# A change to a kernel

A Trainium2 kernel in raw Bass. Each change is traced through the code before it is run; then its result is given, and at the end why.

## The inputs

From the reference program:

~~~python
D_MODEL = 1024
BATCH = 1
SEQ = 512
DEPTH = 2
CHUNK = 64
N_MIXERS = 2
HEAD_DIM_GDN = 128
N_HEADS_GDN = D_MODEL // HEAD_DIM_GDN
GDN_DIM = N_HEADS_GDN * HEAD_DIM_GDN
CONV_K = 4
HEAD_DIM_FOX = 64
N_HEADS_FOX = D_MODEL // HEAD_DIM_FOX
FOX_DIM = N_HEADS_FOX * HEAD_DIM_FOX
Q_BLOCK = 128
N_GROUPS = 4
EXPERTS_PER_GROUP = 8
TOP_K = 2
D_EXPERT = D_MODEL // 4
EPS = 1e-6
kernel_name = 'hybrid_gdn_fox_hmoe_adaln'
_drawn_inputs = setup_inputs
def setup_inputs(seed: int = 0) -> dict:
    key = jax.random.key(seed)
    ks = jax.random.split(key, 24)
    nrm = lambda k, shape, s: jax.random.normal(k, shape, jnp.float32) * s
    n_a = (DEPTH + 1) // N_MIXERS
    n_b = DEPTH // N_MIXERS
    gdn_in = 4 * GDN_DIM + 2 * N_HEADS_GDN
    fox_in = 4 * FOX_DIM + N_HEADS_FOX
    dt = jnp.exp(jax.random.uniform(ks[7], (n_a, N_HEADS_GDN), jnp.float32,
                                    minval=math.log(1e-3), maxval=math.log(1e-1)))
    return {
        'x': nrm(ks[0], (BATCH, SEQ, D_MODEL), 1.0),
        'c': nrm(ks[1], (BATCH, D_MODEL), 1.0),
        'ada_w': nrm(ks[2], (DEPTH, D_MODEL, 6 * D_MODEL), 0.5 * D_MODEL ** -0.5),
        'ada_b': nrm(ks[3], (DEPTH, 6 * D_MODEL), 0.02),
        'gdn_w_in': nrm(ks[4], (n_a, D_MODEL, gdn_in), D_MODEL ** -0.5),
        'gdn_conv': nrm(ks[5], (n_a, CONV_K, 3 * GDN_DIM), CONV_K ** -0.5),
        'gdn_a_log': jnp.log(jax.random.uniform(ks[6], (n_a, N_HEADS_GDN), jnp.float32, minval=1.0, maxval=16.0)),
        'gdn_dt_bias': dt + jnp.log(-jnp.expm1(-dt)),
        'gdn_norm': 1.0 + nrm(ks[8], (n_a, HEAD_DIM_GDN), 0.02),
        'gdn_w_out': nrm(ks[9], (n_a, GDN_DIM, D_MODEL), GDN_DIM ** -0.5),
        'fox_w_in': nrm(ks[10], (n_b, D_MODEL, fox_in), D_MODEL ** -0.5),
        'fox_b_f': 3.0 + nrm(ks[11], (n_b, N_HEADS_FOX), 0.5),
        'fox_q_norm': 1.0 + nrm(ks[12], (n_b, HEAD_DIM_FOX), 0.02),
        'fox_k_norm': 1.0 + nrm(ks[13], (n_b, HEAD_DIM_FOX), 0.02),
        'fox_w_out': nrm(ks[14], (n_b, FOX_DIM, D_MODEL), FOX_DIM ** -0.5),
        'moe_w_group': nrm(ks[15], (DEPTH, D_MODEL, N_GROUPS), D_MODEL ** -0.5),
        'moe_b_group': nrm(ks[16], (DEPTH, N_GROUPS), 0.01),
        'moe_w_router': nrm(ks[17], (DEPTH, D_MODEL, N_GROUPS * EXPERTS_PER_GROUP), D_MODEL ** -0.5),
        'moe_b_router': nrm(ks[18], (DEPTH, N_GROUPS * EXPERTS_PER_GROUP), 0.01),
        'moe_w_gate_up': nrm(ks[19], (DEPTH, N_GROUPS, EXPERTS_PER_GROUP, D_MODEL, 2 * D_EXPERT), D_MODEL ** -0.5),
        'moe_w_down': nrm(ks[20], (DEPTH, N_GROUPS, EXPERTS_PER_GROUP, D_EXPERT, D_MODEL), D_EXPERT ** -0.5),
        'final_norm': 1.0 + nrm(ks[21], (D_MODEL,), 0.02),
    }
def setup_inputs(seed=0):
    import zlib
    import numpy as np
    out = dict(_drawn_inputs(seed))
    spreads = {}
    factors = {'gdn_norm': 6.449,
     'fox_b_f': 21.624,
     'fox_q_norm': 33.433,
     'fox_k_norm': 30.823,
     'moe_b_group': 30.096,
     'moe_b_router': 26.563,
     'final_norm': 7.515}
    for name, (base, spread) in spreads.items():
        noise = np.random.default_rng([zlib.crc32(name.encode()), seed]).standard_normal(out[name].shape)
        drawn = base * np.exp(spread * noise) if base else spread * noise
        out[name] = __import__('jax').numpy.asarray(drawn.astype(out[name].dtype))
    for name, factor in factors.items():
        out[name] = (out[name] * factor).astype(out[name].dtype)
    return out
~~~

## The kernel

This version passes the check below. Parts that the changes do not touch are left out, as marked.

~~~python
from contextlib import ExitStack
import numpy as np
import concourse.bass as bass
from concourse import mybir
F32 = mybir.dt.float32
F32R = mybir.dt.float32r
I32 = mybir.dt.int32
ALU = mybir.AluOpType
ACT = mybir.ActivationFunctionType
AX_X = mybir.AxisListType.X
P = 128
T, D = 512, 1024
NT, KD = T // P, D // P
H = 8
NG, EPG = 4, 8
NE = NG * EPG
# ... lines 17 to 26 left out
WO = 3 * NT
# ... lines 28 to 30 left out
MORE = 16
PAIRS = 7
FIRST = 4
# ... lines 34 to 53 left out
ITEMS, RANK_AT, BASE, CAP = expert_plan()
NI, NP = len(ITEMS), len(RANK_AT)
# ... lines 56 to 60 left out
class Link:
    def __init__(self, eng, sem, passed=None):
        self.eng, self.sem, self.base, self.k, self.passed = eng, sem, 0, 0, passed
    def __call__(self, ins):
        self.k += 1
        ins.then_inc(self.sem, 1)
# ... lines 67 to 80 left out
def build(nc, x, rows, ada_w, ada_b, gdn_w, gdn_ab, gdn_a_log, gdn_dt_bias, gdn_w_out,
          fox_w, fox_f, fox_b_f, fox_w_out, moe_rout_w, moe_rout_b, moe_w_gate_up, moe_w_down, final_norm, out):
    ctx = ExitStack()
    with ctx:
        def sb(name, shape, dt=F32):
            return ctx.enter_context(nc.sbuf_tensor(name, shape, dt))
# ... lines 87 to 90 left out
        def sem(name):
            return ctx.enter_context(nc.semaphore(name))
        def sems(name, n):
            return [sem(f"{name}{i}") for i in range(n)]
        ada_rows = nc.dram_tensor("ada_rows", (12, 4, ADA_W), F32, kind="Internal").ap()
        ada_row = lambda i: ada_rows[i:i + 1].rearrange("a j c -> a (j c)")
# ... lines 97 to 101 left out
        X = sb("X", [P, NT, D])
# ... lines 103 to 114 left out
        ident = sb("ident", [P, P])
        ones = sb("ones", [P, P])
        upto = sb("upto", [P, P])
        before = sb("before", [P, P])
# ... lines 119 to 123 left out
        cact = sb("cact", [P, KD])
        nega = sb("nega", [P, H])
        dtb = sb("dtb", [P, H])
# ... lines 127 to 132 stand in the diff
        iota_i = sb("iota_i", [P, NE], I32)
        iota_e = sb("iota_e", [P, NE])
        iota_r = sb("iota_r", [P, P])
# ... lines 136 to 141 left out
        rstd = sb("rstd", [P, NT])
# ... lines 143 to 145 left out
        jump = sb("jump", [P, FIRST])
        AR = 33 * 512
        arena = sb("arena", [P, AR])
# ... lines 149 to 186 left out
        S = cv(P)
# ... lines 188 to 221 left out
        lg = cv(NT, NG + NE)
        gm, gz, gp, m1, m2, e21, w1, w2 = (cv(NT) for _ in range(8))
        geq, gidx = cv(NT, NG), cv(NT, NG)
        el, oh1, oh2, tmp32 = (cv(NT, NE) for _ in range(4))
        both = cv((NT + 1) * NE)
        oh_first = cv(2 * NT, FIRST)
# ... lines 228 to 231 left out
        slot_p, past, over_p, pos_n, pos_b, pos_m = (cv(2 * NT) for _ in range(6))
        rank_p = cv(2 * NT)
        plan_p = cv(2 * NT, 3)
        reach = cv(2 * NT, NI + 1)
        slot_f = cv(NI + MORE)
        slot_t = cv(NI + MORE)
        slot_i = cv(NI + MORE, dt=I32)
        slot_g = cv(NI + MORE, dt=I32)
        cnt, key, key_f, rank_e, cnt_r, over_r, over_n, before_n, more_at = (cv(NE) for _ in range(9))
        busiest, busy_e = cv(FIRST), cv(FIRST)
        order_f = cv(NP)
        order_i = cv(NP, dt=I32)
        item_f = cv(MORE)
        item_i = cv(MORE, dt=I32)
# ... lines 246 to 250 left out
        down_w = [Dr[:, 0, :], Dr[:, 1, :], hT_rows[:, 0:2048], hT_rows[:, 2048:4096]]
        Y = [arena[:, a:a + NT * D].rearrange("p (n d) -> p n d", n=NT) for a in (0, 8 * D)]
        PS = [ctx.enter_context(nc.psum_tensor(f"PS{i}", [P, 512], F32)) for i in range(8)]
# ... lines 254 to 260 stand in the diff
        ada_in = sems("ada_in", 2)
        ada_first = sems("ada_first", ADA_FIRST // 2)
        ada_part, first_rows_ok = sem("ada_part"), sem("first_rows_ok")
# ... lines 264 to 272 left out
        n_rs, n_h, n_tr, n_ta, n_tb = sem("n_rs"), sem("n_h"), sem("n_tr"), sem("n_ta"), sem("n_tb")
# ... lines 274 to 290 left out
        wo_ps, wo_ok, y1_ok = sem("wo_ps"), sem("wo_ok"), sem("y1_ok")
# ... lines 292 to 297 left out
        r_ps, r_e, r_both, r_rank, r_pos, idx_ok = (sem(n) for n in ("r_ps", "r_e", "r_both", "r_rank", "r_pos", "idx_ok"))
        hr_out = sems("hr_out", 2)
        y_in = ada_first
        slots_ps = sem("slots_ps")
# ... lines 302 to 311 left out
        block = ctx.enter_context(nc.Block())
        t4 = lambda ap: ap.rearrange("p (n j) -> p n j", n=NT)
        over = lambda ap: ap.unsqueeze(2).to_broadcast([P, NT, P])
# ... lines 315 to 322 stand in the diff
                load(ada_bias[0:97:32, item % 2, :], ada_b[item], s)
            def section_loads(w, h, slot, s):
                load(Wr[:, slot].rearrange("p k n -> p (k n)"), w[ds(h, 1)].rearrange("a p n -> p (a n)"), s)
            load(rows_in[:], rows, small_in)
            load(X[:], x.rearrange("a (n p) d -> p (a n) d", p=P), x_in)
            load(abW[:], gdn_ab, small_in)
# ... lines 329 to 331 left out
            for a in range(ADA_FIRST):
                load(first_item(a), ada_w[a // 4, a % 4], ada_first[a // 2])
                if a == 3:
                    section_loads(gdn_w, 0, 0, mix_w[0])
            load(nega[:], gdn_a_log[0].partition_broadcast(P), small2_in)
            load(dtb[:], gdn_dt_bias[0].partition_broadcast(P), small2_in)
            load(bfb[:], fox_b_f[0].partition_broadcast(P), small2_in)
            load(fW[:], fox_f, small2_in)
            load(routB[:], moe_rout_b.partition_broadcast(P), small2_in)
            load(routW[:], moe_rout_w, small2_in)
            sp.wait_ge(ada_ps, 2)
            section_loads(gdn_w, 1, 1, mix_w[1])
            def expert_load(i, e, slot):
                load(Wr[:, slot].rearrange("p k n -> p (k n)"), moe_w_gate_up[i, ds(e, 1)].rearrange("a p n -> p (a n)"), moe_w[slot])
            def down_load(i, e, slot):
                load(down_w[slot], moe_w_down[i, ds(e, 1)].rearrange("a p n -> p (a n)"), moe_d[slot])
# ... lines 348 to 365 left out
            def out_load(w, nh, slot, s):
                load(Wr[:, slot].rearrange("p k n -> p (k n)"), w[nh], s)
            def after_projection(layer):
                sp.wait_ge((proj_ps, fpj_ps)[layer], 4 * H)
                out_load((gdn_w_out, fox_w_out)[layer], 1, 1, mix_w[1])
                if layer == 0:
                    load(X[:], x.rearrange("a (n p) d -> p (a n) d", p=P), x_in)
                else:
                    sp.wait_ge(x_out, 16 * NT)
                    load(X[:], x_rows.rearrange("(n p) d -> p n d", p=P), x_in)
                for e in range(2):
                    expert_load(layer, e, e + 2)
# ... lines 378 to 389 left out
            def sublayer_rows(layer):
                for s in range(2):
                    if layer == 0:
# ... lines 393 to 398 stand in the diff
                else:
                    sp.wait_ge(n_h, 12)
                load(shiftB[:], ada_row(layer * 6 + 3)[0].partition_broadcast(P), bc_in)
                load(scaleB[:], ada_row(layer * 6 + 4)[0].partition_broadcast(P), bc_in)
            def experts(i):
                m = M
                B = i * NI
# ... lines 406 to 411 left out
                for n in range(NT):
                    sp.wait_ge(n_h, 4 * (2 * i + 1) + n + 1)
                    load(h_rows[i][n * P:n * P + P, :], hrow[n % 2], hr_out[n % 2])
# ... lines 415 to 417 left out
                sp.wait_ge(wo_ok, i * WO + 2 * NT)
                load(gateB[:], ada_row(i * 6 + 5)[0].partition_broadcast(P), gate_in)
                sp.wait_ge(r_ps, i + 1)
                for e in range(2, FIRST):
# ... lines 422 to 425 left out
                for s in range(NI):
                    for p in range(FIRST, NP):
# ... lines 428 to 431 left out
                    for p in range(FIRST, NP):
# ... lines 433 to 445 left out
                sp.wait_ge(m["gu_ps"], B + NI)
# ... lines 447 to 484 left out
            for n in range(NT):
                sp.wait_ge(wo_ok, 2 * NT + n + 1)
# ... lines 487 to 506 left out
            load(shiftB[:], final_norm.partition_broadcast(P), bc_in)
            combine_load(1)
            for n in range(NT):
                sp.wait_ge(fin_ok, n + 1)
                load(out[0, n * P:n * P + P, :], X[:, n, :], x_out)
            sp.wait_ge(x_out, 2 * 16 * NT)
        @block.tensor
        def _(pe):
            pairs = [0, 0]
            mm = nc.tensor.matmul
            tr = nc.tensor.transpose
            def tile(ap, n):
                return ap[:, n * P:n * P + P]
            def norm_transposes(phase, n):
                pe.wait_ge(n_h, 4 * phase + n + 1)
                if n >= 2:
                    hT_ready(phase, n - 2)
                for k in range(KD):
                    last = tr(PS[2 + 2 * (n % 2) + k // 4][:, (k % 4) * P:(k % 4) * P + P],
                              hrow[n % 2][:, k * P:k * P + P], ident[:])
                last.then_inc(n_tr, 1)
            def hT_ready(phase, n):
                pe.wait_ge(n_ta, 4 * phase + n + 1)
                pe.wait_ge(n_tb, 4 * phase + n + 1)
# ... lines 531 to 536 stand in the diff
                return last
            pe.wait_ge(consts, 3)
            pe.wait_ge(small_in, 16 * 4)
            tr(PS[0][:, 0:P], rows_in[:], ident[:]).then_inc(cols_ps, 1)
            def quarters(bank, w, q):
                for kk in range(2):
                    for j in range(4):
                        last = mm(bank[32 * j:32 * j + 32, 0:ADA_W], cact[:, 2 * q + kk:2 * q + kk + 1].to_broadcast([P, 32]),
# ... lines 545 to 548 left out
            for a in range(ADA_FIRST):
# ... lines 550 to 552 left out
                if a in (1, 3):
                    norm_transposes(0, a - 1)
                    norm_transposes(0, a)
            pe.wait_ge(first_rows_ok, 2)
            for i in range(2):
                for kk in range(2):
                    at = (2 * i + kk) * 4
                    last = mm(PS[1][:, at:at + 4], ada_acc[:, i, kk * P:kk * P + P], ident[:, 0:P:32], start=True, stop=True)
            last.then_inc(ada_ps, 1)
            for k in range(KD):
                pe.wait_ge(h_mod, k + 1)
                for n in range(NT):
                    last = mm(PS[6][:, n * 2 * H:(n + 1) * 2 * H], tile(hT[:, k, :], n), abW[:, k, :],
                              start=(k == 0 and n == 0), stop=(k == KD - 1 and n == NT - 1))
                last.then_inc(ab_ps, 1)
            def mm3(out_ap, a_hi, a_lo, b_hi, b_lo, k):
                mm(out_ap, a_hi, b_hi, start=(k == 0), stop=False)
                mm(out_ap, a_hi, b_lo, start=False, stop=False)
# ... lines 571 to 591 left out
            mm(PS[5][:, 32:64], ones[:], la, start=True, stop=True).then_inc(decay_ps, 1)
# ... lines 593 to 618 left out
            def delta(d, fill, par, more=True):
# ... lines 620 to 690 left out
                mm(PS[6][:], ones[:], osq, start=True, stop=True).then_inc(sso_ps, 1)
            def out_part(layer, w_sem, ready, fills):
                def fill(a, b):
                    for f in range(2 * (KD - 1) * a // fills, 2 * (KD - 1) * b // fills):
                        u, k = f // (KD - 1), f % (KD - 1)
                        if f == 0:
                            pe.wait_ge(ready, H - 2)
                            pe.wait_ge(w_sem[0], (layer + 1) * MIX_W)
                            out_banks_free(layer, 1)
                        if f == KD - 1:
                            out_banks_free(layer, 0)
                        if f == KD - 2:
                            pe.wait_ge(ready, H - 1)
                        mm(PS[u][:], tile(OT[:, k, :], u), Wr[:, 0, k, :], start=(k == 0), stop=False)
                return fill
            def out_banks_free(layer, less):
                pe.wait_ge(ev_pj if layer == 0 else fev, 4 * H - less)
# ... lines 708 to 713 left out
                step(j * 2 + 2, 0)
                step(j * 2 + 3, 1)
            step(6, 0)
# ... lines 717 to 722 stand in the diff
                    pe.wait_ge(w_sem[nh], (layer + 1) * MIX_W)
                    for n in range(NT):
                        u = nh * NT + n
                        if u >= 2:
                            pe.wait_ge(wo_ok, base + u - 1)
# ... lines 728 to 739 stand in the diff
                pe.wait_ge(r_both, 2 * i + 1)
                mm(PS[5][:, 0:(NT + 1) * NE], before[:], both, start=True, stop=False)
                for a in range(NT):
                    last = mm(PS[5][:, (a + 1) * NE:(NT + 1) * NE], ones[:],
# ... lines 744 to 750 stand in the diff
                slot_products(1, 0, FIRST, oh_first)
                def turn_rows(rows, bank):
                    for k in range(4):
                        last = tr(tile(PS[bank], k), rows[:, k * P:k * P + P], ident[:])
                    return last
                def gate_up_parts(out_bank, rows_t, w):
                    for k in range(KD):
                        at = rows_t[:, k % 4, C * (k // 4):C * (k // 4) + C]
                        for g in range(2):
                            last = mm(out_bank[C * g:C * g + C, 0:DE], at, w[:, k, g * DE:g * DE + DE], start=(k == 0), stop=(k == KD - 1))
                    return last
                def down_parts(out_bank, act_t, w):
                    for k in range(2):
                        for g in range(2):
                            last = mm(out_bank[C * g:C * g + C, :], act_t[:, C * k:C * k + C],
                                      w[:, k * D + g * 512:k * D + g * 512 + 512], start=(k == 0), stop=(k == 1))
                    return last
                def gate_up_two(out_bank, rows_t, ws):
                    for k in range(KD):
                        for g in range(2):
                            for b in range(2):
                                at = C * (k // 4) + 32 * b
                                last = mm(out_bank[C * g + 32 * b:C * g + 32 * b + 32, 0:DE], rows_t[:, k % 4, at:at + 32],
                                          ws[b][:, k, g * DE:g * DE + DE], start=(k == 0), stop=(k == KD - 1))
                    return last
                def down_two(out_bank, act_t, ws):
                    for k in range(2):
                        for g in range(2):
                            for b in range(2):
                                at = C * k + 32 * b
                                last = mm(out_bank[C * g + 32 * b:C * g + 32 * b + 32, :], act_t[:, at:at + 32],
# ... lines 782 to 799 left out
                def turn_act(e):
                    pe.wait_ge(m["ac"], B + e + 1)
                    tr(tile(PS[4], 0), ac[e % 2], ident[:]).then_inc(m["at_ps"], 1)
# ... lines 803 to 832 left out
                pe.wait_ge(m["yo"], B + NI)
                if i == 0:
                    pe.sem_inc(more_pe, 8)
                with pe.If(n_p > 0):
                    with pe.Fori(0, n_p) as j:
# ... lines 838 to 845 left out
                        for u in range(2):
                            pe.wait_ge(more_dve, jj * 4 + (u + 3))
                            tr(tile(PS[4], 0), ac[u], ident[:]).then_inc(more_pe, 1)
# ... lines 849 to 860 left out
            narrow(2, [NT - 1], fW, 2 * H).then_inc(decay_ps, 1)
# ... lines 862 to 881 left out
            def attend(p, fill):
                pe.wait_ge(fev, p * 4 + 2)
                mm(PS[7][:], halves[:], sqr[0], start=True, stop=True).then_inc(fs_ps, 1)
                mm(PS[5][:], halves[:], sqr[1], start=True, stop=True).then_inc(fs_ps, 1)
# ... lines 886 to 938 left out
        def _(act):
            pairs = [0, 0]
            A = nc.scalar.activation
            link = Link(act, act_link)
            eps_ap, one_ap = eps_c[:, 0:1], eps_c[:, 1:2]
            def cp(dst, src):
                return nc.scalar.copy(dst, src)
            def log_exp_tables():
                nc.scalar.preload_act_table_set("natural_log_exp_and_others")
            def rsqrt(dst, src, scale, bias, tmp=None):
                tmp = dst if tmp is None else tmp
                link(A(tmp, src, ACT.Ln, bias=eps_ap[0:dst.shape[0]], scale=scale))
                return A(dst, tmp, ACT.Exp, bias=bias, scale=-0.5)
# ... lines 952 to 966 left out
            def rstd_tile(phase, n):
                link(A(sq_junk, X[:, n, :], ACT.Square, accum_out=ss[:, n:n + 1]))
                rsqrt(rstd[:, n:n + 1], ss[:, n:n + 1], 1.0 / D, 0.0, ss[:, n:n + 1]).then_inc(n_rs, 1)
            def norm(phase):
                for n in range(NT):
                    if phase in (2, 4):
                        if n == 0:
                            scaled_rows(phase, 0)
# ... lines 975 to 982 stand in the diff
            def take_tile(phase, n):
                act.wait_ge(n_tr, 4 * phase + n + 1)
                cp(hT[:, 0:4, n * P:n * P + P], PS[2 + 2 * (n % 2)][:].rearrange("p (k j) -> p k j", k=4)).then_inc(n_ta, 1)
# ... lines 986 to 992 stand in the diff
            for n in range(NT):
                rstd_tile(0, n)
                if n > 0:
                    take_tile(0, n - 1)
            take_tile(0, NT - 1)
# ... lines 998 to 1021 left out
            def delta(d, s, take, par, w_n=None):
                act.wait_ge(k_ps, d + 1)
                for n in range(NT):
                    ins = A(aT[:, n * P:n * P + P], PS[3][:, n * P:n * P + P], ACT.Square, accum_out=ssk[:, n:n + 1])
# ... lines 1026 to 1103 left out
            def experts(i):
# ... lines 1105 to 1149 left out
                for u in range(2):
                    act.wait_ge(m["y"][u], 8 * B + 16 * (NI // 2))
# ... lines 1152 to 1176 left out
            def take_pair(p, m):
                act.wait_ge(fpj_ps, p * 4 + (m + 1))
                if m < 2:
# ... lines 1180 to 1182 left out
                    ins = cp(qkr[m], PS[m][:])
                elif m == 2:
                    after(act, vt_ps, p)
                    ins = cp(vT, PS[0][:])
                else:
                    after(act, sgt_ok, p)
                    ins = A(eg, PS[1][:], ACT.Exp, scale=-1.0)
                ins.then_inc(fev, 1)
# ... lines 1191 to 1241 left out
        def _(dve):
            pairs = [0, 0]
            TT, TS, STT = nc.vector.tensor_tensor, nc.vector.tensor_scalar, nc.vector.scalar_tensor_tensor
            link = Link(dve, dve_link)
            cpv = nc.vector.tensor_copy
            dve.wait_ge(cols_ps, 1)
            cpv(cols[:], PS[0][:, 0:P]).then_inc(cols_ok, 1)
# ... lines 1249 to 1253 left out
            link(TT(xi, xi, xj, ALU.bitwise_xor))
            TS(negtri[:], upto[:], -1.0, -NEG, ALU.add, ALU.mult)
            for l in range(LEVELS):
# ... lines 1257 to 1272 stand in the diff
                dve.wait_ge(n_tr, 4 * phase + n + 1)
                cpv(hT[:, 4:8, n * P:n * P + P], PS[3 + 2 * (n % 2)][:].rearrange("p (k j) -> p k j", k=4)).then_inc(n_tb, 1)
            for n in range(NT):
                dve.wait_ge(n_rs, n + 1)
                if n >= 2:
                    dve.wait_ge(n_tr, n - 1)
                TS(hrow[n % 2], X[:, n, :], rstd[:, n:n + 1], None, ALU.mult).then_inc(n_h, 1)
                if n > 0:
                    take_tile(0, n - 1)
            take_tile(0, NT - 1)
# ... lines 1283 to 1288 left out
            cpv(of_k(modc[:, 0, :]), made[:, 0])
            link(TS(of_k(modc[:, 1, :]), made[:, 1], 1.0, None, ALU.add))
            dve.wait_ge(n_ta, NT)
            for k in range(KD):
                TS(hT[:, k, :], hT[:, k, :], modc[:, 1, k:k + 1], modc[:, 0, k:k + 1], ALU.mult, ALU.add).then_inc(h_mod, 1)
# ... lines 1294 to 1304 left out
            link(TT(hn(t_ab), ab[:, :, 0:H], dtb[:].unsqueeze(1).to_broadcast([P, NT, H]), ALU.add))
            link(TS(t_ab2, t_ab, -1.0, None, ALU.mult))
            TT(t_ab2, t_ab2, t_ab, ALU.min)
            cpv(hn(beta), ab[:, :, H:2 * H]).then_inc(decay_dve, 1)
# ... lines 1309 to 1319 left out
            TS(nbeg, nbeg, -1.0, None, ALU.mult).then_inc(decay_dve, 1)
# ... lines 1321 to 1323 left out
            def conv(s, m, taps_now=range(CONV)):
                src = cin[m % 2]
                for j in taps_now:
# ... lines 1327 to 1331 left out
                    else:
                        ins = STT(out=qkv[m], in0=src[:, j:j + T], scalar=tap, in1=qkv[m], op0=ALU.mult, op1=ALU.add)
                        if j < CONV - 1:
                            link(ins)
                        else:
                            ins.then_inc(conv_ok, 1)
            def exponents(d):
                dve.wait_ge(gb_ps, d + 1)
                for n in range(NT):
                    cs = slice(n * P, n * P + P)
                    ins = STT(out=dT[:, cs], in0=PS[2][:, cs], scalar=gc[:, ds(d * NT + n, 1)], in1=negtri[:],
                              op0=ALU.subtract, op1=ALU.add)
                ins.then_inc(diff_ok, 1)
# ... lines 1345 to 1352 left out
            def delta(d, s, par, split=True):
# ... lines 1354 to 1360 left out
                for n in range(NT):
                    cs = slice(n * P, n * P + P)
                    ins = STT(out=aT[:, cs], in0=product(n, 1), scalar=bj[:, n:n + 1], in1=dT[:, cs], op0=ALU.mult, op1=ALU.mult)
                ins.then_inc(at_ok, 1)
                dve.wait_ge(at_ok, d + 1)
                link(TT(t4(XiT), t4(aT), negmask[:, 0:1, :].to_broadcast([P, NT, P]), ALU.mult))
                TT(t4(XiT), t4(XiT), ident[:].unsqueeze(1).to_broadcast([P, NT, P]), ALU.add).then_inc(xt_ok, 1)
                for n in range(NT):
                    cs = slice(n * P, n * P + P)
                    ins = STT(out=qkT[:, cs], in0=product(n, 0), scalar=rk[:, n:n + 1], in1=dT[:, cs], op0=ALU.mult, op1=ALU.mult)
                ins.then_inc(qkt_ok, 1)
# ... lines 1372 to 1398 left out
                for n in range(NT - 1):
                    dve.wait_ge(s_ps, d * 3 + (n + 1))
                    if n == 0:
                        cpv(S, PS[6][:, 0:P]).then_inc(s_ok, 1)
                    else:
                        dve.wait_ge(s_ok, d * 3 + n)
                        STT(out=S, in0=S, scalar=egl[:, ds(d * NT + n, 1)], in1=PS[6][:, 0:P],
# ... lines 1406 to 1421 left out
            delta(H - 3, H - 2, 1)
            delta(H - 2, H - 1, 0, split=False)
            delta(H - 1, None, 1, split=False)
# ... lines 1425 to 1430 stand in the diff
                    nh, n = u // NT, u % NT
                    cs = slice(nh * 512, nh * 512 + 512)
                    dve.wait_ge(wo_ps, layer * 2 * NT + u + 1)
                    if u > 0:
                        dve.wait_ge(wo_ok, layer * WO + u)
                    link(TT(ymul, PS[u % 2][:], gateB[:, cs], ALU.mult))
                    TT(X[:, n, cs], X[:, n, cs], ymul, ALU.add).then_inc(wo_ok, 1)
# ... lines 1438 to 1457 stand in the diff
                    link(TT(scratch, src, b4(mval, w), ALU.is_equal))
                    link(STT(out=scratch, in0=scratch, scalar=-1000.0, in1=iot(w), op0=ALU.mult, op1=ALU.add))
                    link(red(mi, scratch, AX_X, ALU.min))
                    link(TT(onehot, scratch, b4(mi, w), ALU.is_equal))
                first_max(grp, NG, gm, geq, gidx)
                link(TT(gidx, grp, b4(gm, NG), ALU.subtract))
                g_of = geq.unsqueeze(3).to_broadcast([P, NT, NG, EPG])
                e4 = lambda ap: ap.rearrange("p n (g e) -> p n g e", g=NG)
                link(TT(e4(el), e4(exp_l), g_of, ALU.mult))
                link(TS(e4(tmp32), g_of, -NEG, NEG, ALU.mult, ALU.add))
                link(TT(el, el, tmp32, ALU.add))
                first_max(el, NE, m1, oh1, tmp32)
                link(STT(out=el, in0=oh1, scalar=4 * NEG, in1=el, op0=ALU.mult, op1=ALU.add))
                first_max(el, NE, m2, oh2, tmp32)
                TS(both[:, NT * NE:], oh1[:, 0, :], 0.0, None, ALU.mult)
# ... lines 1473 to 1477 left out
                link(TS(w1, e21, 1.0, None, ALU.add))
# ... lines 1479 to 1481 left out
                for k, oh in enumerate((oh1, oh2)):
                    link(TT(oh_first[:, k * NT:k * NT + NT, :], oh[:, :, 0:FIRST], b4(dest1[:, k, :], FIRST), ALU.mult))
                dve.wait_ge(r_rank, i + 1)
                for k, oh in enumerate((oh1, oh2)):
                    link(TT(tmp32, PS[5][:, 0:NT * NE].rearrange("p (n e) -> p n e", n=NT), oh, ALU.mult))
# ... lines 1487 to 1494 stand in the diff
                ins.then_inc(r_pos, 1)
            all_e = [P, NE, NE]
            inner, outer = (lambda ap: ap.unsqueeze(1).to_broadcast(all_e)), (lambda ap: ap.unsqueeze(2).to_broadcast(all_e))
            per_p = lambda ap, w: ap.unsqueeze(2).to_broadcast([P, 2 * NT, w])
            for_all = lambda ap, w: ap.unsqueeze(1).to_broadcast([P, 2 * NT, w])
            pos = posf.rearrange("p k n -> p (k n)")
            red = nc.vector.tensor_reduce
            def by_rows(i):
                if i == 0:
                    dve.wait_ge(consts, 5)
                link(STT(out=key, in0=cnt, scalar=float(NE), in1=iota_e[:], op0=ALU.mult, op1=ALU.subtract))
# ... lines 1506 to 1509 left out
            def order():
                link(TT(pairs_e, at_rank, inner(iota_e[:]), ALU.mult))
                red(order_f[:, 0:NE], pairs_e, AX_X, ALU.add)
                link(red(mi[:, 0:1], key[:, 0:FIRST], AX_X, ALU.max))
                link(TT(busiest, key[:, 0:FIRST], mi[:, 0:1].to_broadcast([P, FIRST]), ALU.is_equal))
                link(TT(busy_e, busiest, iota_e[:, 0:FIRST], ALU.mult))
                link(red(order_f[:, NE:NP], busy_e, AX_X, ALU.add))
                cpv(order_i, order_f).then_inc(idx_ok, 1)
            def plan_of_rows():
                for k, oh in enumerate((oh1, oh2)):
                    ins = TT(oh_e[:, k * NT:k * NT + NT, :], oh, rank_e.unsqueeze(1).to_broadcast([P, NT, NE]), ALU.mult)
                TS(plan[:, 1, 0:FIRST], busiest, float(C), float(C), ALU.mult, ALU.add)
                link(TT(plan[:, 2, 0:FIRST], busiest, jump[:], ALU.mult))
                link(red(rank_p, oh_e, AX_X, ALU.add))
                link(TT(oh_rank, per_p(rank_p, NE), for_all(iota_e[:], NE), ALU.is_equal))
# ... lines 1525 to 1549 stand in the diff
                link(red(cnt_r, pairs_e, AX_X, ALU.add))
                link(TT(over_r, cnt_r, cap, ALU.subtract))
# ... lines 1552 to 1558 stand in the diff
                link(red(before_n, pairs_e, AX_X, ALU.add))
                link(STT(out=more_at, in0=before_n, scalar=float(C), in1=cap, op0=ALU.mult, op1=ALU.subtract))
                link(TT(oh_e, oh_rank, for_all(more_at, NE), ALU.mult))
                link(red(slot_p, oh_e, AX_X, ALU.add))
                link(TT(slot_p, slot_p, pos, ALU.add))
                link(STT(out=slot_p, in0=over_p, scalar=float(NO_ROW), in1=slot_p, op0=ALU.mult, op1=ALU.add))
                link(TS(slot_p, slot_p, -float(NO_ROW), None, ALU.add))
            def more_items():
                wide = lambda ap: ap.unsqueeze(1).to_broadcast([P, MORE, NE])
                link(TT(item_d, iota_e[:, 0:MORE].unsqueeze(2).to_broadcast([P, MORE, NE]), wide(before_n), ALU.subtract))
                link(TT(item_s, item_d, wide(over_n), ALU.is_lt))
                link(STT(out=item_s, in0=item_d, scalar=-0.5, in1=item_s, op0=ALU.is_gt, op1=ALU.mult))
# ... lines 1571 to 1573 left out
                link(TS(n_half, mi[:, 0:1], 0.5, None, ALU.mult))
                link(TT(pair_f, iota_e[:, 0:PAIRS], n_half.to_broadcast([P, PAIRS]), ALU.is_lt))
                link(red(mi[:, 0:1], pair_f, AX_X, ALU.add))
                cpv(nextra, mi[:, 0:1])
                link(cpv(item_i, item_f))
            def slot_table(part, c0, c1):
                cs = slice(c0, c1)
                made = PS[5][:, 256 + c0:256 + c1]
                dve.wait_ge(slots_ps, part)
                link(TS(slot_t[:, cs], made, 0.5, float(NO_ROW), ALU.is_lt, ALU.mult))
                link(STT(out=slot_f[:, cs], in0=made, scalar=half_m1[:], in1=slot_t[:, cs], op0=ALU.add, op1=ALU.add))
                cpv(slot_i[:, cs], slot_f[:, cs])
                link(TS(slot_t[:, cs], slot_f[:, cs], 2 * T - 0.5, float(-2 * T), ALU.is_ge, ALU.mult))
                TT(slot_g[:, cs], slot_f[:, cs], slot_t[:, cs], ALU.add).then_inc(idx_ok, 1)
            def experts(i):
                m = M
                B = i * NI
                def rows(e, u):
# ... lines 1592 to 1594 left out
                    cpv(xgT[u].rearrange("p k j -> p (k j)"), PS[2 + u][:]).then_inc(m["xt"], 1)
# ... lines 1596 to 1599 left out
                    TT(ac[u], sg[u], PS[u][:, P:2 * P], ALU.mult).then_inc(m["ac"], 1)
                def step(e, q, more=True):
                    product(e, q % 2)
# ... lines 1603 to 1626 stand in the diff
                        e0 = 9 + q
                        step(j * 4 + e0, e0 % 4)
                for e in range(33, NI):
                    step(e, e % 4, more=(e < NI - 1))
# ... lines 1631 to 1633 left out
                with dve.If(n_p > 0):
                    with dve.Fori(0, n_p) as j:
                        jj = so_far(pairs, i, j)
                        for u in range(2):
                            dve.wait_ge(more_pe, jj * 8 + (9 + u))
                            cpv(xgT[u].rearrange("p k j -> p (k j)"), PS[2 + u][:]).then_inc(more_dve, 1)
# ... lines 1640 to 1645 left out
            def combine(i):
# ... lines 1647 to 1652 left out
                for n in range(NT):
                    dve.wait_ge(y1_ok, NT * i + n + 1)
                    link(STT(out=Y[1][:, n, :], in0=Y[1][:, n, :], scalar=w2[:, n:n + 1], in1=Y[0][:, n, :], op0=ALU.mult, op1=ALU.add))
                    link(TT(Y[1][:, n, :], Y[1][:, n, :], gateB[:], ALU.mult))
                    TT(X[:, n, :], X[:, n, :], Y[1][:, n, :], ALU.add).then_inc(wo_ok, 1)
# ... lines 1658 to 1662 left out
            def finish_tile(phase, n):
# ... lines 1664 to 1667 left out
                else:
                    dve.wait_ge(n_rs, 4 * phase + n + 1)
                    STT(out=X[:, n, :], in0=X[:, n, :], scalar=rstd[:, n:n + 1], in1=shiftB[:], op0=ALU.mult, op1=ALU.mult).then_inc(fin_ok, 1)
# ... lines 1671 to 1681 left out
            STT(out=lf, in0=tf1, scalar=0.0, in1=tf2, op0=ALU.min, op1=ALU.subtract).then_inc(decay_dve, 1)
            dve.wait_ge(decay_ps, 3)
            TS(cumn[0:2 * H, :], PS[5][0:2 * H, :], -1.0, None, ALU.mult).then_inc(decay_dve, 1)
            def attend(p):
                dve.wait_ge(fr_ok, p * 2 + 1)
                STT(out=qh, in0=qkr[0], scalar=cols[:, 105:106], in1=sqr[0], op0=ALU.mult, op1=ALU.mult).then_inc(qkh_ok, 1)
                dve.wait_ge(fr_ok, p * 2 + 2)
                STT(out=kh, in0=qkr[1], scalar=cols[:, 106:107], in1=sqr[1], op0=ALU.mult, op1=ALU.mult).then_inc(qkh_ok, 1)
                for qt in range(NT):
                    w = (qt + 1) * P
                    for a in range(2):
# ... lines 1693 to 1701 left out
                        TS(nmx[:, u:u + 1], mx[:, u:u + 1], -1.0, None, ALU.mult).then_inc(sc_ok, 1)
                    for a in range(2):
# ... lines 1704 to 1706 left out
                        TS(pS[a][:, 0:w], pS[a][:, 0:w], rinv[:, u:u + 1], None, ALU.mult).then_inc(pn_ok, 1)
# ... lines 1708 to 1723 left out
        def _(pool):
# ... lines 1725 to 1767 left out
            def head_rows(s):
# ... lines 1769 to 1772 left out
                g.tensor_copy(taps[:].unsqueeze(2), cols[:, 0:3 * CONV * KD].rearrange("p (c h) -> p c h", h=KD)[:, :, ds(s, 1)])
                g.tensor_copy(lah, la[:, ds(s * NT, NT)]).then_inc(row_ok, 1)
            def delta(d, s, par):
                if s is not None:
                    head_rows(s)
                pool.wait_ge(at_ok, d + 1)
# ... lines 1779 to 1785 stand in the diff
            with pool.Fori(0, 3) as j:
                delta(j * 2 + 1, j * 2 + 2, 1)
                delta(j * 2 + 2, j * 2 + 3, 0)
            delta(7, None, 1)
            def experts(i):
                m = M
                B = i * NI
                rows_of = h_rows[i].rearrange("t (h c) -> (t h) c", h=2)
                pool.wait_ge(wo_ps, (i + 1) * 2 * NT)
                for u in range(4):
                    ins = g.memset(xg[u], 0.0)
                link(ins)
# ... lines 1798 to 1842 left out
                def gather_more(j, u):
                    g.tensor_copy(gidx_i[:, u, :], slot_g[:, ds(j * 2 + (u + NI), 1)]).then_inc(more_cp[i], 1)
                def scatter_more(j, u):
                    g.tensor_copy(sidx[:, 2 + u, :], slot_i[:, ds(j * 2 + (u + NI), 1)]).then_inc(more_cp[i], 1)
# ... lines 1847 to 1849 left out
                pool.wait_ge(m["xt_ps"], B + NI - 2)
# ... lines 1851 to 1884 left out
                for u in range(2):
                    pool.wait_ge(m["y"][u], 8 * B + 16 * (NI // 2))
# ... lines 1887 to 1892 left out
            for r in range(NE):
                g.memset(plan[:, 0, r:r + 1], float(BASE[r]))
                ins = g.memset(plan[:, 1, r:r + 1], float(CAP[r]))
            ins.then_inc(consts, 1)
# ... lines 1897 to 1965 left out
~~~

## The check

Each version is built for the chip and then run in the instruction-level simulator with its race detector on. The run must end, and the outputs must be finite and agree with the reference within bounds. A version can fail by a data race, a semaphore race, a deadlock, NaN or inf, wrong values, a read of memory that it has not written, or a refusal by the build. The simulator fills memory that was never written with NaN and refuses most reads of bytes that still belong to an earlier tile.

## Change 1, to the kernel above

~~~diff
--- before.py
+++ after.py
@@ -127,6 +127,7 @@
         bfb = sb("bfb", [P, 2 * H])
         routB = sb("routB", [P, 2, NG + NE])
         routW = sb("routW", [P, 2, KD, NG + NE])
+        modq = sb("modq", [P, 2, 2, KD])
         abW = sb("abW", [P, KD, 2 * H])
         fW = sb("fW", [P, KD, 2 * H])
         taps = sb("taps", [P, 3 * CONV])
@@ -254,7 +255,9 @@
         consts = sem("consts")
         small_in, small2_in = sem("small_in"), sem("small2_in")
         x_in = sem("x_in")
-        cols_ps, cols_ok = sem("cols_ps"), sem("cols_ok")
+        cols_ps = sem("cols_ps")
+        cols_ok = cols_ps
+        modq_in = sem("modq_in")
         act_setup = sem("act_setup")
         dve_link, act_link, pool_link = sem("dve_link"), sem("act_link"), sem("pool_link")
         pool_passed, dve_passed = sem("pool_passed"), sem("dve_passed")
@@ -315,8 +318,8 @@
         @block.sync
         def _(sp):
             pairs = [0, 0]
-            def load(dst, src, s):
-                sp.dma_start(dst, src).then_inc(s, 16)
+            def load(dst, src, s, slow=False):
+                sp.dma_start(dst, src, allow_slow_non_contiguous=slow).then_inc(s, 16)
             def ada_load(item, q, slot):
                 load(Dr[:, slot, :], ada_w[item, q], ada_in[slot])
             def bias_load(item, s):
@@ -393,6 +396,8 @@
                         sp.wait_ge(ada_out[s], 16 * ADA_HEADS)
                 if layer == 1:
                     sp.wait_ge(wo_ok, WO)
+                for j in range(2):
+                    load(modq[:, layer, j, :], ada_row(layer * 6 + 3 + j)[0].rearrange("(k p) -> p k", p=P), modq_in, slow=True)
                 load(gateB[:], ada_row(layer * 6 + 2)[0].partition_broadcast(P), gate_in)
                 if layer == 0:
                     sp.wait_ge(ot_ok, H)
@@ -531,6 +536,8 @@
             def narrow(phase, tiles, w, width):
                 for n in tiles:
                     hT_ready(phase, n)
+                    if phase % 2 and n == 0:
+                        pe.wait_ge(r_pos, 4 * (phase // 2) + 1)
                     for k in range(KD):
                         last = mm(PS[6][:, n * width:(n + 1) * width], tile(hT[:, k, :], n), w[:, k, :],
                                   start=(k == 0), stop=(k == KD - 1))
@@ -717,6 +724,11 @@
             step(7, 1)
             delta(H - 1, out_part(0, mix_w, ot_ok, 4 * KD), 1, more=False)
             def out_projection(layer, w_sem, ready, ready_n):
+                pe.wait_ge(modq_in, 32 * (layer + 1))
+                for k in range(KD):
+                    last = mm(PS[3][:, 0:NG + NE], modq[:, layer, 0, k:k + 1].to_broadcast([P, P]), routW[:, layer, k, :],
+                              start=(k == 0), stop=(k == KD - 1))
+                last.then_inc(slots_ps, 1)
                 pe.wait_ge(ready, ready_n)
                 base = layer * WO
                 for nh in range(2):
@@ -728,12 +740,21 @@
                         for k in range(KD - 1 if u < 2 else 0, KD):
                             last = mm(PS[u % 2][:], tile(OT[:, k, :], n), Wr[:, nh, k, :], start=(k == 0), stop=(k == KD - 1))
                         last.then_inc(wo_ps, 1)
-                        if u >= NT + 2:
-                            norm_transposes(2 * layer + 1, u - NT - 2)
-                for n in range(2):
-                    narrow(2 * layer + 1, [n], routW[:, layer], NG + NE)
-                    norm_transposes(2 * layer + 1, n + 2)
+                        if u > NT:
+                            rows_turned(layer, u - NT - 1)
+                        if u == NT + 2:
+                            narrow(2 * layer + 1, [0], routW[:, layer], NG + NE)
+                narrow(2 * layer + 1, [1], routW[:, layer], NG + NE)
+                rows_turned(layer, NT - 1)
                 narrow(2 * layer + 1, [2, 3], routW[:, layer], NG + NE).then_inc(r_ps, 1)
+            def rows_turned(layer, n):
+                phase = 2 * layer + 1
+                pe.wait_ge(wo_ok, layer * WO + NT + n + 1)
+                if n >= 2:
+                    hT_ready(phase, n - 2)
+                for k in range(KD):
+                    last = tr(PS[2 + 2 * (n % 2) + k // 4][:, (k % 4) * P:(k % 4) * P + P], X[:, n, k * P:k * P + P], ident[:])
+                last.then_inc(n_tr, 1)
             def experts(i):
                 m = M
                 B = i * NI
@@ -744,7 +765,7 @@
                               both[:, a * NE:(a + 1) * NE].unsqueeze(1).to_broadcast([P, NT - a, NE]), start=False, stop=(a == NT - 1))
                 last.then_inc(r_rank, 1)
                 def slot_products(part, c0, c1, cols_of):
-                    pe.wait_ge(r_pos, 3 * i + part)
+                    pe.wait_ge(r_pos, 4 * i + 1 + part)
                     for u in range(2 * NT):
                         last = mm(PS[5][:, 256 + c0:256 + c1], place[:, u, :], cols_of[:, u, 0:c1 - c0], start=(u == 0), stop=(u == 2 * NT - 1))
                     last.then_inc(slots_ps, 1)
@@ -975,8 +996,10 @@
                         if n < NT - 1:
                             scaled_rows(phase, n + 1)
                     act.wait_ge(wo_ok, (phase - 1) // 2 * WO + (NT if phase % 2 else 2 * NT) + n + 1)
+                    if phase % 2 and n == NT - 1:
+                        take_tile(phase, n - 1)
                     rstd_tile(phase, n)
-                    if 0 < n and phase < 4:
+                    if 0 < n and phase < 4 and not (phase % 2 and n == NT - 1):
                         take_tile(phase, n - 1)
                 if phase < 4:
                     take_tile(phase, NT - 1)
@@ -986,7 +1009,7 @@
             nc.scalar.preload_act_table(ACT.Silu)
             act.wait_ge(consts, 4)
             act.wait_ge(small_in, 16 * 4)
-            act.wait_ge(cols_ok, 1)
+            act.wait_ge(cols_ok, 2)
             A(cact[:], cols[:, 96:104], ACT.Silu).then_inc(act_setup, 1)
             log_exp_tables()
             act.wait_ge(x_in, 16)
@@ -1257,16 +1280,17 @@
                 link(TS(xl, xi, l, None, ALU.logical_shift_right))
                 link(TS(xf, xl, 1.0, -1.0, ALU.is_equal, ALU.mult))
                 link(TT(negmask[:, l, :], xf, before[:], ALU.mult))
-            dve.wait_ge(cols_ok, 1)
+            dve.wait_ge(cols_ok, 2)
             def scale_one(phase):
                 dve.wait_ge(bc_in, 32 * phase)
                 link(TS(scaleB[:], scaleB[:], 1.0, None, ALU.add))
             def h_tile(phase, n):
                 dve.wait_ge(n_rs, 4 * phase + n + 1)
                 if n >= 2:
-                    dve.wait_ge(n_tr, 4 * phase + n - 1)
                     if phase % 2:
                         dve.wait_ge(hr_out[n % 2], 16 * (2 * (phase // 2) + n // 2))
+                    else:
+                        dve.wait_ge(n_tr, 4 * phase + n - 1)
                 link(STT(out=hrow[n % 2], in0=X[:, n, :], scalar=rstd[:, n:n + 1], in1=scaleB[:], op0=ALU.mult, op1=ALU.mult))
                 TT(hrow[n % 2], hrow[n % 2], shiftB[:], ALU.add).then_inc(n_h, 1)
             def take_tile(phase, n):
@@ -1425,6 +1449,13 @@
             head_out(H - 1, 1)
             def out_projection(layer):
                 phase = 2 * layer + 1
+                dve.wait_ge(modq_in, 32 * (layer + 1))
+                link(TS(modq[:, layer, 1, :], modq[:, layer, 1, :], 1.0, None, ALU.add))
+                dve.wait_ge(slots_ps, 4 * layer + 1)
+                TT(routB[:, layer, :], routB[:, layer, :], PS[3][:, 0:NG + NE], ALU.add)
+                for k in range(KD):
+                    ins = TS(routW[:, layer, k, :], routW[:, layer, k, :], modq[:, layer, 1, k:k + 1], None, ALU.mult)
+                ins.then_inc(r_pos, 1)
                 dve.wait_ge(x_in, 16 * (layer + 2))
                 dve.wait_ge(gate_in, 16 * (2 * layer + 1))
                 for u in range(2 * NT):
@@ -1438,20 +1469,22 @@
                     if u == NT:
                         scale_one(phase)
                     if u > NT:
+                        take_tile(phase, u - NT - 1)
+                    if NT < u < 2 * NT - 1:
                         h_tile(phase, u - NT - 1)
-                    if u == 2 * NT - 1:
-                        take_tile(phase, 0)
-                take_tile(phase, 1)
+                    if u == 2 * NT - 2:
+                        h_tile(phase, 2)
+                take_tile(phase, NT - 1)
                 h_tile(phase, NT - 1)
-                for n in range(2, NT):
-                    take_tile(phase, n)
             def route(i):
                 red = nc.vector.tensor_reduce
                 b4 = lambda ap, w: ap.unsqueeze(2).to_broadcast([P, NT, w])
                 iot = lambda w: iota_e[:, 0:w].unsqueeze(1).to_broadcast([P, NT, w])
                 dve.wait_ge(r_ps, i + 1)
-                link(TT(lg, PS[6][:, 0:NT * (NG + NE)].rearrange("p (n c) -> p n c", n=NT),
-                        routB[:, i, :].unsqueeze(1).to_broadcast([P, NT, NG + NE]), ALU.add))
+                for n in range(NT):
+                    ins = STT(out=lg[:, n, :], in0=PS[6][:, n * (NG + NE):(n + 1) * (NG + NE)], scalar=rstd[:, n:n + 1], in1=routB[:, i, :],
+                              op0=ALU.mult, op1=ALU.add)
+                link(ins)
                 grp, exp_l = lg[:, :, 0:NG], lg[:, :, NG:]
                 def first_max(src, w, mval, onehot, scratch):
                     link(red(mval, src, AX_X, ALU.max))
@@ -1487,8 +1520,9 @@
                     link(red(posf[:, k, :], tmp32, AX_X, ALU.add))
                 cpv(cnt, PS[5][:, NT * NE:(NT + 1) * NE])
                 place_slots(posf.rearrange("p k n -> p (k n)"))
-                slot_table(3 * i + 1, 0, FIRST)
                 by_rows(i)
+                slot_table(4 * i + 2, 0, FIRST)
+                order()
             def place_slots(pos):
                 for u in range(2 * NT):
                     ins = TS(place[:, u, :], iota_r[:], pos[:, u:u + 1], None, ALU.is_equal)
@@ -1525,25 +1559,26 @@
                 link(TT(look.rearrange("p (u a) e -> p u a e", a=3), oh_rank.unsqueeze(2).to_broadcast([P, 2 * NT, 3, NE]),
                         plan[:].unsqueeze(1).to_broadcast([P, 2 * NT, 3, NE]), ALU.mult))
                 link(red(plan_p.rearrange("p u a -> p (u a)"), look, AX_X, ALU.add))
-            def place_in(slots, n, first, last, old):
+            def blocks_of(slots, n):
                 link(TS(pos_n, slots, 1.0 / C, None, ALU.mult))
                 link(TT(reach[:, :, 0:n], per_p(pos_n, n), for_all(iota_r[:, 0:n], n), ALU.is_ge))
                 link(red(pos_b, reach[:, :, 0:n], AX_X, ALU.add))
                 link(STT(out=pos_m, in0=pos_b, scalar=-float(C), in1=slots, op0=ALU.mult, op1=ALU.add))
                 link(TS(pos_m, pos_m, float(C), None, ALU.add))
+            def place_in(first, last, old):
                 w = last - first
                 dve.wait_ge(slots_ps, old)
                 link(TT(oh_item[:, :, 0:w], per_p(pos_b, w), for_all(iota_r[:, first + 1:last + 1], w), ALU.is_equal))
                 link(TT(oh_item[:, :, 0:w], oh_item[:, :, 0:w], per_p(dest1[:].rearrange("p k n -> p (k n)"), w), ALU.mult))
                 place_slots(pos_m)
-            def item_rows(i):
+            def item_rows():
                 link(TT(slot_p, pos, plan_p[:, :, 0], ALU.add))
                 link(TS(past, pos, C - 0.5, None, ALU.is_ge))
                 link(TT(past, past, plan_p[:, :, 2], ALU.mult))
                 link(TT(slot_p, slot_p, past, ALU.add))
                 link(TT(over_p, pos, plan_p[:, :, 1], ALU.is_ge))
                 link(STT(out=slot_p, in0=over_p, scalar=float(C * NI), in1=slot_p, op0=ALU.mult, op1=ALU.add))
-                place_in(slot_p, NI + 1, FIRST, NI, 3 * i + 1)
+                blocks_of(slot_p, NI + 1)
             def rows_over():
                 cap = plan[:, 1, :]
                 link(TT(pairs_e, at_rank, inner(cnt), ALU.mult))
@@ -1552,7 +1587,7 @@
                 link(TS(over_n, over_r, 0.5, None, ALU.is_gt))
                 for b in range(1, NB):
                     link(STT(out=over_n, in0=over_r, scalar=b * C + 0.5, in1=over_n, op0=ALU.is_gt, op1=ALU.add))
-            def more_places(i):
+            def more_places():
                 cap = plan[:, 1, :]
                 link(TT(pairs_e, inner(iota_e[:]), outer(iota_e[:]), ALU.is_lt))
                 link(TT(pairs_e, pairs_e, inner(over_n), ALU.mult))
@@ -1603,24 +1638,25 @@
                     if more and (not isinstance(e, int) or e >= 1):
                         rows(e + 1, (q + 1) % 2)
                 rows(0, 0)
+                plan_of_rows()
                 rows(1, 1)
-                order()
                 step(0, 0)
-                plan_of_rows()
+                item_rows()
                 step(1, 1)
-                item_rows(i)
+                place_in(FIRST, NI, 4 * i + 2)
                 step(2, 2)
-                slot_table(3 * i + 2, FIRST, NI)
+                slot_table(4 * i + 3, FIRST, NI)
                 step(3, 3)
                 rows_over()
                 step(4, 0)
-                more_places(i)
+                more_places()
                 step(5, 1)
-                place_in(slot_p, MORE + 1, 0, MORE, 3 * i + 2)
+                blocks_of(slot_p, MORE + 1)
+                place_in(0, MORE, 4 * i + 3)
                 step(6, 2)
                 more_items()
                 step(7, 3)
-                slot_table(3 * i + 3, NI, NI + MORE)
+                slot_table(4 * i + 4, NI, NI + MORE)
                 step(8, 0)
                 with dve.Fori(0, 6) as j:
                     for q in range(4):
@@ -1779,7 +1815,7 @@
                 passed()
                 for l in range(1, LEVELS):
                     g.tensor_tensor(t4(nt[l]), t4(aT), negmask[:, l:l + 1, :].to_broadcast([P, NT, P]), ALU.mult).then_inc(nt_ok, 1)
-            pool.wait_ge(cols_ok, 1)
+            pool.wait_ge(cols_ok, 2)
             head_rows(0)
             weights_lo(1, KD)
             delta(0, 1, 0)
~~~

### Trace

1. The hunks, in order:
   - new SBUF `modq` [P,2,2,8];
   - `cols_ok` becomes an alias of `cols_ps`, its printed waits rise to 2, and `modq_in` is added;
   - `load` gains `slow`;
   - SP loads rows 3 and 4 into `modq`;
   - PE `narrow` waits on `r_pos`;
   - PE `out_projection` multiplies the shift by `routW` into PS[3], then turns `X` itself through `rows_turned`;
   - slot-product counts go from 3 to 4 per layer;
   - ACT takes tile 2 before `rstd_tile(3)`;
   - DVE `h_tile` drops `n_tr` in odd phases;
   - DVE `out_projection` rescales `routW` and extends `routB`;
   - DVE reorders its takes, and `lg` uses `rstd`;
   - `route` runs `by_rows` before `slot_table`, then `order`;
   - `place_in` is split and the expert steps are reshuffled.

2. Can the aliased semaphore let a waiter through early? PE's transpose makes it 1; DVE waits for 1, copies and makes it 2. ACT, DVE and Pool wait for 2. DVE's increment always follows PE's, so 2 means the copy landed. Closed.

3. `modq`: two DMAs of 16 each per layer give 32, then 64, matching `32 * (layer + 1)`. The destination is [128,8]; the DRAM row of 1024 is viewed as `(k p) -> p k`. The strided side is DRAM, which is slow but legal, and the flag is given. Are rows 3 and 4 written by then? SP has passed `ada_out[s], 16 * ADA_HEADS`, and the later `shiftB` load of row 3 adds only `ot_ok` among the printed waits. The producing lines are left out; nothing printed contradicts it.

4. The shift product: out[m,c] = sum over p,k of shift[k*128+p] * `routW[p,layer,k,c]`, 36 columns of PS[3], one bank, start at k=0. It needs unscaled `routW`. DVE scales only after `slots_ps >= 4*layer+1`, which PE's last product raises. DVE then increments `r_pos` to 4*layer+1, and `narrow` waits for 1 (phase 1) or 5 (phase 3). PE therefore reads scaled weights only afterwards. `modq[:,layer,1]` is linked before its use as a scalar. The earlier users of PS[3] lie partly in omitted lines.

5. Is PS[3] overwritten before DVE reads it? The first `rows_turned` comes at u=5 and waits for `wo_ok` base+5. DVE raises that after the `routB` addition in program order. Closed.

6. Deadlock around the new turns, layer 0:
   - u=5: PE emits `wo_ps` 6, then turns tile 0 after `wo_ok` 5. DVE u=5 raises `wo_ok` 6 and takes tile 0.
   - u=6: PE turns tile 1 after `wo_ok` 6; `narrow([0])` needs both takes of tile 0. ACT reaches its take after `rstd_tile(1)`, which needs `wo_ok` 6. DVE u=6 raises 7, takes tile 1 and makes h tiles 1 and 2; `hr_out[0] >= 16` comes from SP storing tile 0.
   - u=7: PE turns tile 2 after `wo_ok` 7. DVE raises 8 and takes tile 2.
   - PE runs `narrow([1])`, then turns tile 3; ACT and DVE take it.

   No cycle appears.

7. The removed `n_tr` wait: in odd phases PE no longer reads `hrow`, and the store's `hr_out` wait stays. The arithmetic holds: rstd * (X·scaled W) + (bias + shift·W) equals the former logits. `rstd` is ordered for DVE by the `n_rs` waits in `h_tile`.

8. Counts: `slots_ps` goes 1 (shift), 2, 3, 4, and the tables wait for 4i+2, 4i+3, 4i+4. `r_pos` goes 1, 2, 3, 4, and parts 1 to 3 wait for 4i+1+part. `place_in` waits for 4i+2, then 4i+3, before overwriting `place`. `idx_ok` still rises first by the table and then by `order`. All agree.

9. The `route` tail. New sequence on DVE:
   `cpv(cnt, PS[5][:, NT * NE:(NT + 1) * NE])`, then `place_slots`, which is eight `TS(place[:, u, :], iota_r[:], pos[:, u:u + 1], ...)` ended by `ins.then_inc(r_pos, 1)`, then `by_rows`, whose first instruction is `link(STT(out=key, in0=cnt, ...))`. Does anything make DVE wait for the copy to finish before `key` reads `cnt`? The copy carries no link. `place_slots` increments `r_pos`, but DVE does not wait on it here. For i=0 the only wait is `consts, 5`, raised by setup rather than by the copy; for i=1 there is none.

10. What covered it before? `slot_table(3*i+1, ...)` stood between. Its `dve.wait_ge(slots_ps, part)` needs PE's products, which need `r_pos` from the last `place` instruction, issued after the copy. That chain and the table's links ordered `cnt`. The diff moves `by_rows` in front of that wait.

11. Do the eight intervening instructions close it? The Trainium skill's Vector engine page says DRAIN is not a data-visibility fence and that a same-engine read after write is treated as needing a semaphore. It also reports one measured case where an intervening op removed staleness on silicon; that is an observation of values, not a semaphore edge. The kernel itself waits on its own DVE results, such as `dve.wait_ge(at_ok, d + 1)` after the `aT` writes. A detector that accepts only waits sees an unordered write and read of `cnt`, on every schedule.

12. Remaining moves. `order` follows `slot_table`, whose links cover `by_rows`' results. `plan_of_rows` reads `busiest`, linked in `order`. `item_rows` ends with linked `pos_b` and `pos_m` before `place_in`. `more_places` and `blocks_of` keep linked chains. No further fault is found.

13. Weighing: counts, banks and progress hold. The one fault is `key` reading `cnt` with no wait behind `cpv(cnt, ...)`. It is structural, first met in layer 0's `route`; values would probably still be right. The forecast is a data race, with some doubt over whether the detector treats distant DVE instructions as ordered.

Verdict before the run: it fails with a data race (chance of passing: 27 in 100).

### Result

The version failed with a data race.

~~~text
RaceCondition: Single-core race (core 0)
READ(arena) without proper synchronization with prior op WRITE(arena) which is DVE instruction #601, but this READ is only synchronized with DVE instructions through #600.
Prior Instruction I-11917 : DVE TensorCopy wait:S[dve_link]>=181 out=[dt.float32@arena_set+14564:[[16896, 128], [1, 32]]] in=[dt.float32@PS5_set+128:[[512, 128], [1, 32]]] 
Current Instruction I-11927 : DVE TensorScalarPtr wait:S[consts]>=5 out=[dt.float32@arena_set+14596:[[16896, 128], [1, 32]]] in=[dt.float32@arena_set+14564:[[16896, 128], [1, 32]], 32, dt.float32@iota_e_set:[[32, 128], [1, 32]]] op0=AluOpType.mult reverse0=False op1=AluOpType.subtract reverse1=False apply_transpose=False is_tensor_scalar_addr=False is_scalar_tensor_tensor=True is_tensor_tensor_scan=False negate_second_output=False  update:S[dve_link]++1
~~~

## Trying a fix

Steps 9 to 11 found this. DVE #601 is `cpv(cnt, ...)`, reading PS5 at 128; the current instruction is `key`, waiting only for `consts` at 5, hence cover through #600. The copy itself needs a link; no other printed place repeats the slip.

~~~diff
--- before.py
+++ after.py
@@ -1519,5 +1519,5 @@
                     link(TT(tmp32, PS[5][:, 0:NT * NE].rearrange("p (n e) -> p n e", n=NT), oh, ALU.mult))
                     link(red(posf[:, k, :], tmp32, AX_X, ALU.add))
-                cpv(cnt, PS[5][:, NT * NE:(NT + 1) * NE])
+                link(cpv(cnt, PS[5][:, NT * NE:(NT + 1) * NE]))
                 place_slots(posf.rearrange("p k n -> p (k n)"))
                 by_rows(i)
~~~

The link gives the copy its own increment of `dve_link`, and the wait for it likely stands before `place_slots`, so `key` reads a finished `cnt`. It takes no space and leaves `r_pos` and `slots_ps` as they were; a wait on an earlier DVE result cannot close a cycle. The left-out `by_rows` lines now run beside PE's slot products, and layer 1's shift product enters PS[3] before `ready`; either may hide another fault. Chance of passing: 77 in 100.

The patched version passed the check.

The pass confirms that the link on the copy ends the race and that no further fault shows in the simulator; the patched version was not run on a chip. The patch cures the fault and keeps every hunk. The lines in which `Link` makes DVE wait are left out, so the try's place for that wait, before `place_slots`, is inferred. "The copy itself needs a link" is too strong: `dve.wait_ge(r_pos, 4 * i + 2)` before `by_rows(i)` would also order the pair. No hunk was tested alone.

## Why change 1 failed

The deciding rule is from the Trainium skill's Vector engine page: DRAIN does not make a same-engine read after write safe. Before the change, the `slots_ps` wait in `slot_table(3 * i + 1, 0, FIRST)` covered the copy, through `r_pos` and PE's products. That page also records that one intervening DVE op removed the staleness, and here eight `place` writes intervene, so harm on a chip is unlikely but not settled.

The trace in hindsight. Steps 9 to 11 decided it, and they hold. Step 11's "on every schedule" stands: at i=0 the `consts` wait does not come from the copy, and at i=1 no wait stands there, so no printed wait orders the pair in either layer; the run stopped at i=0.

The patched version keeps the other hunks and adds only the link. Its pass bears out, in the simulator, the counts of step 8, the progress of the turns in step 6 and step 12's finding of no further fault. Steps 3 and 4 rested partly on left-out lines, for the production of the rows and the earlier users of PS[3]; the pass shows no fault there.

To carry over. When a change moves a consumer ahead of a block that contained a semaphore wait, check every unlinked same-engine write that the consumer reads, since that wait may have been its only ordering.
